# A change to a kernel

A Trainium2 kernel in raw Bass. Each change is traced through the code before it is run; then its result is given, and at the end why.

## The inputs

From the reference program:

~~~python
D_MODEL = 1024
BATCH = 1
SEQ = 1024
DEPTH = 1
RWKV_HEAD = 64
D_RWKV = D_MODEL // 2
N_RWKV_HEADS = D_RWKV // RWKV_HEAD
DECAY_LORA = 64
AAA_LORA = 64
GATE_LORA = 160
LN_X_EPS = 64e-5
D_CONV = D_MODEL // 2
CONV_WIDTH = 3
N_MEM = 256
N_XHEADS = 4
XHEAD_DIM = D_MODEL // N_XHEADS
D_FF = 4 * D_MODEL
RMS_EPS = 1e-6
SPLITS = (D_RWKV, D_RWKV, D_RWKV, DECAY_LORA, AAA_LORA, GATE_LORA,
          D_CONV, D_CONV, D_CONV,
          D_MODEL, D_MODEL)
D_IN = sum(SPLITS)
RWKV_COLS = 3 * D_RWKV + DECAY_LORA + AAA_LORA + GATE_LORA
CHUNK = 64
SB_BLOCK = 128
EPS = 1e-6
DN_HEADS = 4
DN_DK = 128
DN_DV = 128
DN_CONV = 4
SB_HEADS = 8
SB_DH = 64
DN_WIDTH = DN_HEADS * DN_DV
SB_WIDTH = SB_HEADS * SB_DH
N_BRANCH = 2
A_QKV1 = 2 * DN_HEADS * DN_DK + DN_WIDTH
A_Z1 = A_QKV1 + DN_WIDTH
A_B1 = A_Z1 + DN_HEADS
A_A1 = A_B1 + DN_HEADS
B_QKV1 = A_A1 + 3 * SB_WIDTH
B_Z1 = B_QKV1 + SB_WIDTH
G1 = B_Z1 + N_BRANCH * D_MODEL
PROJ_WIDTH = G1
_drawn_inputs = setup_inputs
def setup_inputs(seed=0):
    out = dict(first_inputs(seed))
    for name, value in second_inputs(seed + 1).items():
        if name != "x":
            out[name + "_2"] = value
    return out
def setup_inputs(seed=0):
    import zlib
    import numpy as np
    out = dict(_drawn_inputs(seed))
    spreads = {}
    factors = {'b_gate': 8.0,
     'w_lora_w': 8.0,
     'a0': 5.452,
     'k_k': 3.851,
     'k_a': 3.616,
     'ln_x_w': 3.795,
     'ln_x_b': 8.0,
     'norm_xattn': 8.0,
     'norm_mem': 6.83,
     'norm_gain_2': 4.627,
     'b_gate_2': 8.0,
     'dn_out_gain_2': 8.0,
     'sb_q_gain_2': 8.0,
     'sb_k_gain_2': 8.0}
    for name, (base, spread) in spreads.items():
        noise = np.random.default_rng([zlib.crc32(name.encode()), seed]).standard_normal(out[name].shape)
        drawn = base * np.exp(spread * noise) if base else spread * noise
        out[name] = __import__('jax').numpy.asarray(drawn.astype(out[name].dtype))
    for name, factor in factors.items():
        out[name] = (out[name] * factor).astype(out[name].dtype)
    return out
~~~

## The kernel

This version passes the check below. Parts that the changes do not touch are left out, as marked.

~~~python
from contextlib import ExitStack
import concourse.bass as bass
from concourse import mybir
F32 = mybir.dt.float32
F32R = mybir.dt.float32r
ALU = mybir.AluOpType
ACT = mybir.ActivationFunctionType
AX_X = mybir.AxisListType.X
P = 128
SEQ = 1024
HALF = 512
D = 1024
# ... lines 13 to 42 left out
    def wait(self, eng, value=None):
# ... lines 44 to 60 left out
class Weights:
    def __init__(self, core, sources, turns, shift=0):
        self.core, self.sources, self.turns, self.shift = core, sources, turns, shift
# ... lines 64 to 135 left out
    def multiply_early(self, pe, parts, hi, lo, before, banks=None):
# ... lines 137 to 187 left out
    def done(self, eng, i, u):
        eng.wait_ge(self.core.tile_done, self.t0 + i * self.per + (u + 1))
# ... lines 190 to 202 left out
    def __init__(self, c, name, weights, dst, gain=None):
        self.c, self.name, self.weights, self.dst = c, name, weights, dst
# ... lines 205 to 212 left out
    def round(self, act, k):
        c = self.c
        act.activation(self.dst[0][:, k], c.x[:, k], ACT.Copy, scale=self.gain(k)).then_inc(self.rounded, 1)
# ... lines 216 to 312 left out
    c.w_hi = sb("w_hi", [P, 3, KT, P], F32R)
# ... lines 314 to 356 left out
def add_product(c, name, weights, src, late=None):
# ... lines 358 to 362 left out
    with nc.Block() as block:
# ... lines 364 to 398 left out
        def _(dve):
            for k in range(KT):
                weights.done(dve, k // 2, k % 2)
# ... lines 402 to 414 left out
class LastProjection:
    def __init__(self, c, w, merged):
# ... lines 417 to 426 left out
        self.rounded, self.split, self.done, self.taken = (c.sem(f"last_{n}") for n in ("rounded", "split", "done", "taken"))
# ... lines 428 to 461 left out
    def run(self, out):
        c = self.c
        with c.nc.Block() as block:
# ... lines 465 to 491 left out
            def _(pe):
                for k in range(2, KT):
                    pe.wait_ge(self.split, k + 1)
                    for t in range(TILES):
                        last = self.products(pe, 0, k, t)
                        if k == KT - 1:
                            last.then_inc(self.done, 1)
                for t in range(TILES):
# ... lines 500 to 502 left out
                    last.then_inc(self.done, 1)
            @block.vector
            def _(dve):
                for n in range(2 * TILES):
                    t = n % TILES
                    dve.wait_ge(self.done, n + 1)
# ... lines 509 to 511 left out
HK = KT // 2
# ... lines 513 to 596 left out
    def round(self, act, o):
        if o >= self.total:
            return
        kind, unit, m, count = self.place(o)
        wait(act, self.used, o - RING + 1)
        at_unit, src = self.source(o)
        if kind == "pair" and m in self.SUMS:
            act.wait_ge(self.pooled, count + self.SUMS[m])
        else:
            self.wait_loaded(act, at_unit)
        act.copy(self.hi(o)[:], src).then_inc(self.rounded, 1)
# ... lines 608 to 641 left out
        w_hi, w_lo = self.hi(o), self.lo(o)
# ... lines 643 to 649 left out
    def plain_tile(self, pe, k, banks, hi, lo, before=None):
# ... lines 651 to 664 left out
    def multiply_early(self, pe, parts, hi, lo, before, banks=None):
# ... lines 666 to 701 left out
def xo_mlp(c, s, src, late):
# ... lines 703 to 716 left out
    formed = {n: c.sem(f"mlp_t{n}_formed") for n in (2, 3, 4)}
# ... lines 718 to 738 left out
    with nc.Block() as block:
# ... lines 740 to 760 left out
        def _(pe):
# ... lines 762 to 793 left out
            def down_first(g):
                o, done = s.down_op(g, 0), 8 * g
# ... lines 796 to 801 left out
                for k in range(HK):
                    for place, h in enumerate(down_halves(0)):
                        pe.wait_ge(hid_ready, done + (4, 4, 7 - h, 6 + 2 * (1 - h))[k] if k != 2 else done + (5, 7)[h])
# ... lines 805 to 824 left out
        def _(act):
            def scaled(n, j, bank):
                act.activation(ps[:, bank], c.x[:, HK + j, half[1]], ACT.Copy, scale=gain(HK + j)).then_inc(zed[n], 1)
            def round_t(n, t, j, bank):
                act.wait_ge(formed[n], j + 1)
# ... lines 830 to 943 left out
        def _(dve):
# ... lines 945 to 957 left out
            def form_t2(j):
# ... lines 959 to 961 left out
                less(j, 0, t2_bank[j]).then_inc(formed[2], 1)
            def form_t3(j):
                dve.wait_ge(zed[3], j + 1)
                less(j, 1, t3_bank[j]).then_inc(formed[3], 1)
            def form_t4(j):
                dve.wait_ge(t_split[2], j + 1)
                less(HK + j, 0, t2_bank[j]).then_inc(formed[4], 1)
            def split_t(n, t, j, bank):
                dve.wait_ge(t_rounded[n], j + 1)
                dve.tensor_tensor(t[1][:, j], ps[:, bank], t[0][:, j].bitcast(F32), ALU.subtract).then_inc(t_split[n], 1)
            def split_t4(j):
                split_t(4, t4, j, t2_bank[j])
            def split_t3(j):
                split_t(3, t3, j, t3_bank[j])
            for k in range(KT):
# ... lines 977 to 984 left out
                else:
# ... lines 986 to 992 left out
                    split_t(2, t2, j, t2_bank[j])
# ... lines 994 to 1093 left out
class LoraTail:
    def __init__(self, c, weights):
        self.c, self.weights = c, weights
    def act_copy(self, act, plain, mu):
        c = self.c
        self.weights.done(act, 0, 2)
# ... lines 1100 to 1109 left out
def rwkv_features(c):
# ... lines 1111 to 1114 left out
    weights = Weights(c, [lambda i, o=o: tile(i, 1, o) for o in order], CT)
# ... lines 1116 to 1148 left out
    def build(scan_in, tail):
        weights.begin()
        with nc.Block() as block:
# ... lines 1152 to 1243 left out
            def _(act):
# ... lines 1245 to 1258 left out
                def copy(i, n):
                    weights.done(act, i, n)
# ... lines 1261 to 1359 left out
def make_masks(c, pool, temp, masks, done):
# ... lines 1361 to 1374 left out
    for b in range(2):
        blk = slice(BLOCK * b, BLOCK * (b + 1))
        pool.tensor_copy(masks[blk, 0:PER_BLOCK], level[blk, 0:PER_BLOCK, blk]).then_inc(done, 1)
        for n, src in enumerate((c.ident, c.upper, c.upper_eq)):
            pool.tensor_copy(masks[blk, PER_BLOCK + n], src[blk, blk]).then_inc(done, 1)
# ... lines 1380 to 1428 left out
    for bank, buf, which in ((banks[1], t, 0), (banks[2], t_t, 1)):
# ... lines 1430 to 2100 left out
class HalfSums:
    def __init__(self, c, name, places, raw, banks, inplace=False):
# ... lines 2103 to 2110 left out
        self.formed, self.rounded, self.split = ({n: c.sem(f"{name}_t{n}_{what}") for n in (1, 2, 3, 4)}
                                                 for what in ("formed", "rounded", "split"))
# ... lines 2113 to 2116 left out
    def pool_form(self, pool, j):
# ... lines 2118 to 2123 left out
        pool.tensor_tensor(raw, raw, self.h(1, j, 0), ALU.subtract).then_inc(self.formed[1], 1)
    def first_split(self, eng, j):
        eng.wait_ge(self.rounded[1], j + 1)
        eng.tensor_tensor(self.t[1][1][:, j], self.raw[j % len(self.raw)][:], self.t[1][0][:, j].bitcast(F32), ALU.subtract).then_inc(self.split[1], 1)
# ... lines 2128 to 2130 left out
    def act_round(self, act, n, j):
        act.wait_ge(self.formed[{3: 2, 2: 4}.get(n, n)], j + 1)
        act.copy(self.t[n][0][:, j], self.raw[j % len(self.raw)][:] if n == 1 else self.c.ps[:, self.banks[n]]).then_inc(self.rounded[n], 1)
    def dve_form(self, dve, n, j):
# ... lines 2135 to 2139 left out
        else:
            dve.wait_ge(self.formed[3 if n == 2 else 2], j + 1)
# ... lines 2142 to 2152 left out
        ins.then_inc(self.formed[n], 1)
# ... lines 2154 to 2167 left out
    def multiply_early(self, pe, parts, hi, lo, before, banks=None):
# ... lines 2169 to 2174 left out
def first_gates(c, w_in, bias):
    nc, ps, name = c.nc, c.ps, "mix"
    gate_tile_of, conv_tile_of = tile_of(w_in, RWKV_COLS + 3 * D_RWKV), tile_of(w_in, RWKV_COLS)
    weights = EarlyPart(c, [lambda i, u=u: gate_tile_of(0, 1, u // 2 + (u % 2) * KT) for u in range(4)], 1)
    weights.slots = 2
    out = scratch(c, f"{name}_gates", [2, KT, P, SEQ])
    half = [slice(0, HALF), slice(HALF, SEQ)]
    def build(following):
# ... lines 2183 to 2199 left out
        gated, h12_read = c.sem(f"{name}_gated"), c.sem(f"{name}_h12_read")
# ... lines 2201 to 2222 left out
        with nc.Block() as block:
# ... lines 2224 to 2271 left out
            def _(pool):
# ... lines 2273 to 2278 left out
                weights.done(pool, 0, 2)
                s.pool_products(pool, 0, before_third=lambda: weights.done(pool, 0, 3))
# ... lines 2281 to 2287 left out
            def _(pe):
# ... lines 2289 to 2295 left out
                for u in range(4):
# ... lines 2297 to 2301 left out
                    elif u == 3:
                        between(u)(0)
                        weights.part(pe, out_banks, c.h_hi, c.h_lo, range(HK), u).then_inc(h12_read, 1)
# ... lines 2305 to 2346 left out
                        side.pe_spreads(pe, n)
                    s.product(pe, o + 5, ps[:, C], *b22, start=False).then_inc(s.used, 1)
                    pe.wait_ge(xcopied, 3 * p + 3)
                    s.product(pe, o + 6, ps[:, DD], *t.at(4), start=False, before=after_split(4)).then_inc(s.used, 1)
                for p in range(n_pairs):
                    pair(p)
                pe.wait_ge(free[1], n_pairs - n_gates)
                pe.wait_ge(free[2], n_pairs - n_gates)
                pe.wait_ge(side.split, 2 * CT)
                def before(k):
                    if k >= CT:
                        pe.wait_ge(split, (4, 4, 7, 8)[k - CT])
                following.multiply_early(pe, [([ps[:, 0], ps[:, 1]], range(CT)), ([ps[:, 2], ps[:, 3]], range(CT, KT))],
                                         c.br_hi, c.br_lo, before)
            @block.scalar
            def _(act):
                def gate_tile(u):
                    weights.done(act, 0, u)
                    for h in range(2):
                        wait(act, stored[2 * (u % 2) + h], 16 * (u // 2))
                    act.activation(sig[u % 2][:], ps[:, 2 * (u % 2):2 * (u % 2) + 2].rearrange("p b n -> p (b n)"), ACT.Sigmoid,
                                   bias=vec(c, bias, u // 2 + (u % 2) * KT)).then_inc(gated, 1)
                def finished(p, m):
                    if m == 1:
                        act.wait_ge(xadded, 2 * p + 2)
                    else:
                        act.wait_ge(s.used, s.PAIR_OPS * p + places[m][2] + 1)
                def gate_quarter(p, m):
                    n, h, product = places[m]
                    g, k = row(p, n)
                    finished(p, m)
                    act.wait_ge(stored[2 * n + h], 16 * (2 + p))
                    act.activation(sig[n][:, half[h]], ps[:, bank(p, m)], ACT.Sigmoid, bias=vec(c, bias, k + g * KT)).then_inc(gated, 1)
                def copy_quarter(p, m):
                    finished(p, m)
                    q = p - n_gates
                    wait(act, ended, q - q // 3)
                    act.copy(u_in[places[m][1]][:, 2:HALF + 2], ps[:, bank(p, m)]).then_inc(free[m], 1)
                def round_quarter(p, m):
                    n, h, product = places[m]
                    q = (p - n_gates) // 3
                    i = conv_at(p, n)[1]
                    act.wait_ge(made, 4 * q + m + 1)
                    act.copy(c.br_hi[:, CT + i, half[h]], y[:, i, half[h]]).then_inc(rounded, 1)
                def seed_u(p):
                    A, E, B, C, DD = banks(p)
                    act.wait_ge(s.used, s.PAIR_OPS * p + 1)
                    wait(act, xadded, 2 * p)
                    if p == 0:
                        act.wait_ge(gated, 4)
                    act.copy(ps[:, B], ps[:, A]).then_inc(xcopied, 1)
                def keep_fifth(p):
                    act.wait_ge(s.used, s.PAIR_OPS * p + 2)
                    wait(act, xadded, 2 * p)
                    act.copy(fifth[:], ps[:, banks(p)[1]]).then_inc(xcopied, 1)
                def seed_last(p):
                    A, E, B, C, DD = banks(p)
                    act.wait_ge(s.used, s.PAIR_OPS * p + 5)
                    if p <= n_gates:
                        act.wait_ge(gated, gates_until(p - 1, 3))
                    else:
                        act.wait_ge(free[3], p - n_gates)
                    act.copy(ps[:, DD], ps[:, B]).then_inc(xcopied, 1)
                act.wait_ge(c.x_spilled, 16 * KT)
                t.act_begin(act, 0)
                t.act_round(act, 3, 0)
                t.act_round(act, 2, 0)
                t.act_round(act, 4, 0)
                t.act_begin(act, 1)
                gate_tile(0)
                side.act_square(act, 0)
                t.act_round(act, 3, 1)
                t.act_round(act, 2, 1)
                side.act_root(act, 0)
                t.act_round(act, 4, 1)
                t.act_begin(act, 2)
                gate_tile(1)
                side.act_late(act, 0)
                side.act_square(act, 1)
                t.act_round(act, 3, 2)
# ... lines 2427 to 2449 stand in the diff
                        side.act_square(act, n)
                    seed_u(p)
                    s.round(act, o + 4)
                    keep_fifth(p)
                    if p == 1:
                        side.act_square(act, n)
                    if p > 1:
                        side.act_root(act, n)
                    s.round(act, o + 5)
                    if p == 1:
                        side.act_root(act, n)
                    s.round(act, o + 6)
                    if p == 0:
                        side.act_late(act, 1)
                    gate_quarter(p, 0)
                    s.round(act, o + 7)
                    if p == 0:
                        side.act_square(act, n)
                    seed_last(p)
                    if p == 0:
                        side.act_root(act, n)
                    s.round(act, o + 8)
                    if p:
                        side.act_late(act, n)
                    gate_quarter(p, 1)
                    s.round(act, o + 9)
                    gate_quarter(p, 2)
                    s.round(act, o + 10)
                    gate_quarter(p, 3)
                    if p == 0:
                        side.act_late(act, n)
                for p in range(n_gates, n_pairs):
                    o, last = s.PAIR_OPS * p, products_of(p)
                    seed_u(p)
                    s.round(act, o + 4)
                    keep_fifth(p)
                    s.round(act, o + 5)
                    s.round(act, o + 6)
                    if not last:
                        copy_quarter(p, 0)
                    s.round(act, o + 7)
                    if last:
                        round_quarter(p, 0)
                    seed_last(p)
                    s.round(act, o + 8)
                    if last:
                        round_quarter(p, 1)
                    s.round(act, o + 9)
                    if last:
                        round_quarter(p, 2)
                    else:
                        copy_quarter(p, 2)
                    s.round(act, o + 10)
                    if last:
                        round_quarter(p, 3)
            @block.vector
            def _(dve):
                v = c.v_steps
                def form(j, *which):
                    for n in which:
                        t.dve_form(dve, n, j)
                def split_t(j, *which):
                    for n in which:
                        t.dve_split(dve, n, j)
                def add_fifth(p):
                    A, E, B, C, DD = banks(p)
                    dve.wait_ge(s.used, s.PAIR_OPS * p + 3)
                    dve.wait_ge(xcopied, 3 * p + 2)
                    if p <= n_gates:
                        dve.wait_ge(gated, gates_until(p - 1, 2 if p else 3))
                    else:
                        dve.wait_ge(free[2], p - n_gates)
                    dve.tensor_tensor(ps[:, C], ps[:, B], fifth[:], ALU.add).then_inc(xadded, 1)
                def end_fifth(p):
                    A, E, B, C, DD = banks(p)
                    dve.wait_ge(s.used, s.PAIR_OPS * p + 5)
                    dve.wait_ge(xcopied, 3 * p + 3)
                    dve.tensor_tensor(ps[:, E], ps[:, B], fifth[:], ALU.add).then_inc(xadded, 1)
                def finished(p, m):
                    if m == 1:
                        dve.wait_ge(xadded, 2 * p + 2)
                    else:
                        dve.wait_ge(s.used, s.PAIR_OPS * p + places[m][2] + 1)
                def scale_u(p, m):
                    h = places[m][1]
                    finished(p, m)
                    dve.wait_ge(free[0 if h == 0 else 2], p - n_gates + 1)
                    ins = dve.tensor_tensor(u_in[h][:, 2:HALF + 2], u_in[h][:, 2:HALF + 2], ps[:, bank(p, m)], ALU.mult)
                    ins.then_inc(free[m], 1)
                    dve.wait_ge(free[m], p - n_gates + 1)
                def taps(p):
                    i, q = conv_at(p, 0)[1], (p - n_gates) // 3
                    dve.wait_ge(padded, 1)
                    if p == n_gates:
                        for sem in stored:
                            dve.wait_ge(sem, 16 * (2 + n_gates))
                        dve.wait_ge(side.split, 2 * CT)
                    v.mark(dve.tensor_copy(u_in[1][:, 0:2], u_in[0][:, HALF:HALF + 2]))
                    v.wait(dve)
                    for h in range(2):
                        u, acc = u_in[h], ps[:, 6 + h]
                        v.mark(dve.tensor_scalar(acc, u[:, 2:HALF + 2], vec(c, "conv_w", i + 2 * CT), None, ALU.mult))
                        for tap in (1, 0):
                            v.wait(dve)
                            ins = dve.scalar_tensor_tensor(out=acc if tap else y[:, i, half[h]], in0=u[:, tap:HALF + tap],
                                                           scalar=vec(c, "conv_w", i + tap * CT), in1=acc, op0=ALU.mult, op1=ALU.add)
                            v.mark(ins)
                    v.wait(dve)
                    dve.sem_inc(ended, 1)
                def gate_y(p, m):
                    n, h, product = places[m]
                    i = conv_at(p, n)[1]
                    finished(p, m)
                    dve.tensor_tensor(y[:, i, half[h]], y[:, i, half[h]], ps[:, bank(p, m)], ALU.mult).then_inc(made, 1)
                    dve.wait_ge(made, 4 * ((p - n_gates) // 3) + m + 1)
                    dve.sem_inc(free[m], 1)
                def split_y(p, m):
                    n, h, product = places[m]
                    q = (p - n_gates) // 3
                    i = conv_at(p, n)[1]
                    dve.wait_ge(rounded, 4 * q + m + 1)
                    dve.tensor_tensor(c.br_lo[:, CT + i, half[h]], y[:, i, half[h]], c.br_hi[:, CT + i, half[h]].bitcast(F32),
                                      ALU.subtract).then_inc(split, 1)
                dve.wait_ge(c.x_spilled, 16 * KT)
                dve.memset(u_in[0][:, 0:2], 0.0).then_inc(padded, 1)
                form(0, 3, 2, 4)
                split_t(0, 3, 2, 4)
                side.dve_centre(dve, 0)
                form(1, 3, 2, 4)
                split_t(1, 3, 2, 4)
                side.dve_invert(dve, 0)
                side.dve_apply(dve, 0)
                side.dve_finish(dve, 0)
# ... lines 2583 to 2593 stand in the diff
                    n = p + 2
                    if p:
                        side.dve_centre(dve, n)
                        add_fifth(p)
                        side.dve_invert(dve, n)
                        side.dve_apply(dve, n)
                        end_fifth(p)
                    else:
                        add_fifth(p)
                        side.dve_finish(dve, 1)
                        side.dve_centre(dve, n)
                        end_fifth(p)
                        side.dve_invert(dve, n)
                        side.dve_apply(dve, n)
                    side.dve_finish(dve, n)
                for p in range(n_gates, n_pairs):
                    add_fifth(p)
                    if products_of(p):
                        gate_y(p, 0)
                        end_fifth(p)
                        gate_y(p, 1)
                        split_y(p, 0)
                        gate_y(p, 2)
                        split_y(p, 1)
                        gate_y(p, 3)
                        split_y(p, 2)
                        split_y(p, 3)
                    else:
                        end_fifth(p)
                        scale_u(p, 1)
                        scale_u(p, 3)
                        taps(p)
    return weights, build
def pair_gates(c, name, w_in, first_column, bias):
    nc, ps = c.nc, c.ps
    tile = tile_of(w_in, first_column)
    weights = EarlyPart(c, [lambda i, u=u: tile(0, 1, u // 2 + (u % 2) * KT) for u in range(4)], 1, shift=1)
    weights.slots = 2
    out = scratch(c, f"{name}_gates", [2, KT, P, SEQ])
    half = [slice(0, HALF), slice(HALF, SEQ)]
    def build(side, late, following):
        nonlocal weights
        weights.begin()
        aux = (c.aux_base + 31) // 32 * 32
        x_base, tail_base = c.h_base - BRANCH, aux + 2 * BRANCH
        s = PairStream(c, name, [tile(0, 1, 2 * i + k + g * KT) for i in range(1, 4) for g in range(2) for k in range(2)],
                       ring=(2, 1, 4, 0, 3), shift=1)
        t = HalfSums(c, name, {1: x_base, 2: x_base + 16384, 3: aux + 16384, 4: aux + BRANCH + 16384}, (tail_base + 14336, tail_base + 16384),
                     banks={3: 5, 2: 6, 4: 7})
        sig = [tail(c, 6144 + 4096 * n, f"{name}_sig{n}", [P, SEQ]) for n in range(2)]
        fifth = tail(c, 18432, f"{name}_fifth", [P, HALF])
        factor = nc.alloc_sbuf_tensor_at(f"{name}_factor", [P, SEQ], F32, offset=c.w_base + 4096 * RING)
        factor_loaded, freed, gated = (c.sem(f"{name}_{n}") for n in ("factor_loaded", "freed", "gated"))
        stored = [c.sem(f"{name}_stored{n}") for n in range(4)]
        xcopied, xadded = c.sem(f"{name}_xcopied"), c.sem(f"{name}_xadded")
        A, E, B, C, DD = 4, 1, 2, 3, 0
        quarters = ((A, 0, 0, 3), (E, 1, 1, 4), (C, 0, 1, 5), (DD, 1, 0, 6))
        b11 = [lambda k, buf=buf: buf[:, k, half[0]] for buf in (c.h_hi, c.h_lo)]
        b21 = [lambda k, buf=buf: buf[:, HK + k, half[0]] for buf in (c.h_hi, c.h_lo)]
        b22 = [lambda k, buf=buf: buf[:, HK + k, half[1]] for buf in (c.h_hi, c.h_lo)]
        n_pairs = s.pairs
        where = lambda p: (1 + p // 2, p % 2)
        def row(p, n):
            i, g = where(p)
            return g, 2 * i + n
        with nc.Block() as block:
            @block.sync
            def _(sp):
                def store_tile(u):
                    sp.wait_ge(gated, u + 1)
                    for h in range(2):
                        sp.dma_start(out[u % 2, u // 2, :, half[h]], sig[u % 2][:, half[h]]).then_inc(stored[2 * (u % 2) + h], 16)
                def store_quarter(p, m):
                    bank, n, h, product = quarters[m]
                    g, k = row(p, n)
                    sp.wait_ge(gated, 4 + 4 * p + m + 1)
                    sp.dma_start(out[g, k, :, half[h]], sig[n][:, half[h]]).then_inc(stored[2 * n + h], 16)
                sp.dma_start(factor[:], late.row.broadcast_to([P, SEQ])).then_inc(factor_loaded, 16)
                side.load(sp, 0)
                for u in (2, 3):
# ... lines 2674 to 2697 left out
            def _(pool):
# ... lines 2699 to 2701 left out
                t.first_split(pool, 0)
                t.first_split(pool, 1)
# ... lines 2704 to 2706 left out
                t.first_split(pool, 2)
                t.first_split(pool, 3)
                weights.done(pool, 0, 2)
# ... lines 2710 to 2762 left out
            def _(act):
# ... lines 2764 to 2787 left out
                t.act_round(act, 3, 0)
                t.act_round(act, 1, 0)
                t.act_round(act, 2, 0)
                t.act_round(act, 4, 0)
                t.act_begin(act, 1)
                t.act_round(act, 1, 1)
                side.act_square(act, 0)
                t.act_round(act, 3, 1)
                side.act_root(act, 0)
                t.act_round(act, 2, 1)
                t.act_round(act, 4, 1)
# ... lines 2799 to 2801 left out
                t.act_round(act, 1, 2)
                gate_tile(1)
                t.act_round(act, 3, 2)
                t.act_round(act, 2, 2)
                t.act_round(act, 4, 2)
                t.act_begin(act, 3)
                side.act_square(act, 1)
                t.act_round(act, 1, 3)
# ... lines 2810 to 2813 left out
                t.act_round(act, 3, 3)
                side.act_late(act, 1)
                t.act_round(act, 2, 3)
                t.act_round(act, 4, 3)
                s.round(act, 2)
                weights.done(act, 0, 3)
# ... lines 2820 to 2847 left out
            def _(dve):
                def evict(u):
                    weights.done(dve, 0, u)
# ... lines 2851 to 2872 left out
                def form(j, *which):
                    for n in which:
                        t.dve_form(dve, n, j)
# ... lines 2876 to 2878 left out
                form(0, 3, 2, 4)
# ... lines 2880 to 2882 left out
                form(1, 3, 2, 4)
# ... lines 2884 to 2888 left out
                form(2, 3, 2, 4)
# ... lines 2890 to 2892 left out
                form(3, 3, 2)
                side.dve_apply(dve, 1)
                form(3, 4)
# ... lines 2896 to 2914 left out
def merge(c, name, w_a, w_b):
    nc = c.nc
    top, low = w_a.rearrange("(k p) n -> p k n", p=P), w_b.rearrange("(k p) n -> p k n", p=P)
    weights = Weights(c, [lambda i, u=u: tuple(w[:, :, bass.ds(i * (2 * P) + u * P, P)] for w in (top, low)) for u in range(2)],
                      KT // 2)
# ... lines 2920 to 2923 left out
    def build(following, x_back=False):
# ... lines 2925 to 2934 left out
        with nc.Block() as block:
# ... lines 2936 to 2998 left out
            def _(dve):
                def turn(i):
                    for u in range(2):
                        gate_a, gate_b = gates[u]
                        weights.done(dve, i, u)
# ... lines 3004 to 3023 left out
class Vectors:
# ... lines 3025 to 3029 left out
    def pieces(self, group):
        d = self.c.dram
        for name, n in VECTORS:
# ... lines 3033 to 3050 left out
            for k, (at_row, src) in enumerate(parts):
                done = 0
                while done < src.shape[0]:
                    s, q = divmod(at_row + done, P)
                    m = min(src.shape[0] - done, P - q)
                    w = src.shape[1]
                    first = k * 64 if name.startswith("sb_") else 0
                    if s == group:
                        yield self.rows[q:q + m, s, first:first + w], src[done:done + m, :]
                    done += m
# ... lines 3061 to 3170 left out
class MemoryKeys:
    TILES = 16
    RAW = 4
    def __init__(self, c, start):
# ... lines 3175 to 3184 left out
        self.rounded, self.split, self.done = c.sem("kv_rounded"), c.sem("kv_split"), c.sem("kv_done")
# ... lines 3186 to 3199 left out
    def round(self, act, j):
        act.wait_ge(self.loaded[j % self.RAW], 16 * (j // self.RAW + 1))
        wait(act, self.done, j - 2)
        act.copy(self.hi[j % 3][:], self.raw[j % self.RAW][:]).then_inc(self.rounded, 1)
# ... lines 3204 to 3207 left out
    def products(self, pe, j):
# ... lines 3209 to 3216 left out
        last.then_inc(self.done, 1)
# ... lines 3218 to 3274 left out
    def round(self, act, k):
        act.wait_ge(self.scaled, k + 1)
        act.copy(self.c.h_hi[:, k], self.whole[k % 2][:]).then_inc(self.rounded, 1)
# ... lines 3278 to 3281 left out
def start_to_loras(c):
# ... lines 3283 to 3298 left out
    weights = Weights(c, [lambda i, u=u: tile(i, 3, 12 + u) for u in range(3)], 1)
# ... lines 3300 to 3304 left out
    def build(following):
        weights.begin()
        with nc.Block() as block:
            @block.sync
            def _(sp):
# ... lines 3310 to 3324 left out
                sp.wait_ge(memory.done, 16)
# ... lines 3326 to 3337 left out
            def _(pool):
                start.pool(pool)
                pool.wait_ge(memory.done, 16)
# ... lines 3341 to 3364 left out
            def _(act):
# ... lines 3366 to 3373 left out
                for j in range(4, 16):
                    memory.round(act, j)
                    if j == 10:
                        act.wait_ge(norm.made, 1)
                        act.wait_ge(memory.done, 8)
# ... lines 3379 to 3387 left out
                act.wait_ge(memory.done, 16)
# ... lines 3389 to 3393 left out
                for u in range(2):
                    weights.done(act, 0, u)
# ... lines 3396 to 3438 left out
def queries(c):
    nc = c.nc
    weights = residual_weights(c, c.dram["w_q"][0])
# ... lines 3442 to 3445 left out
    def build(norm):
        with nc.Block() as block:
# ... lines 3448 to 3465 left out
            def _(dve):
                norm.dve_factor(dve)
                def turn(i):
                    for u in range(2):
                        weights.done(dve, i, u)
# ... lines 3471 to 3666 left out
def second_projections(c, late):
    nc, d = c.nc, c.dram
    w = d["w_in_2"][0]
    kinds, weights = SECOND_KINDS, late.weights
# ... lines 3671 to 3723 left out
    with nc.Block() as block:
# ... lines 3725 to 3951 left out
        def _(dve):
# ... lines 3953 to 3959 left out
            def take(n, i):
                u = kinds.index(n)
                weights.done(dve, i, u)
# ... lines 3963 to 4946 left out
~~~

## The check

Each version is built for the chip and then run in the instruction-level simulator with its race detector on. The run must end, and the outputs must be finite and agree with the reference within bounds. A version can fail by a data race, a semaphore race, a deadlock, NaN or inf, wrong values, a read of memory that it has not written, or a refusal by the build. The simulator fills memory that was never written with NaN and refuses most reads of bytes that still belong to an earlier tile.

## Change 1, to the kernel above

~~~diff
--- before.py
+++ after.py
@@ -2427,23 +2427,23 @@
                 t.act_round(act, 2, 2)
                 t.act_round(act, 4, 2)
                 t.act_begin(act, 3)
+                weights.done(act, 0, 2)
+                for m in (0, 1):
+                    s.round(act, m)
+                act.wait_ge(h12_read, 1)
+                for j in range(HK - 1):
+                    act.wait_ge(t.formed[3], j + 1)
+                    t.act_round(act, 1, j)
                 side.act_root(act, 1)
                 gate_tile(2)
-                for m in (0, 1):
-                    s.round(act, m)
-                for j in range(HK):
-                    if j == 0:
-                        act.wait_ge(h12_read, 1)
-                    if j == HK - 1:
-                        t.act_round(act, 3, 3)
-                    act.wait_ge(t.formed[3], j + 1)
-                    t.act_round(act, 1, j)
+                t.act_round(act, 3, 3)
+                t.act_round(act, 1, 3)
                 t.act_round(act, 2, 3)
-                t.act_round(act, 4, 3)
                 weights.done(act, 0, 3)
                 s.round(act, 2)
                 gate_tile(3)
                 s.round(act, 3)
+                t.act_round(act, 4, 3)
                 for p in range(n_gates):
                     o, n = s.PAIR_OPS * p, p + 2
                     if p > 1:
@@ -2583,11 +2583,15 @@
                 side.dve_centre(dve, 1)
                 form(2, 3, 2, 4)
                 split_t(2, 3, 2, 4)
-                form(3, 3, 2, 4)
-                split_t(3, 3, 2)
-                for j in range(HK):
-                    t.first_split(dve, j)
-                split_t(3, 4)
+                form(3, 3)
+                t.first_split(dve, 0)
+                t.first_split(dve, 1)
+                form(3, 2)
+                t.first_split(dve, 2)
+                form(3, 4)
+                t.first_split(dve, 3)
+                split_t(3, 2)
+                split_t(3, 3, 4)
                 side.dve_invert(dve, 1)
                 side.dve_apply(dve, 1)
                 for p in range(n_gates):
~~~

### Trace

1. The diff by hunk.
 - ACT: `weights.done(act, 0, 2)` and `s.round` 0 and 1 move ahead of `side.act_root(act, 1)` and `gate_tile(2)`. These touch `tile_done`, the pair ring's hi slots, banks 0 and 1, and `gated`.
 - ACT: `h12_read` is waited once, then T1 rounds for j = 0, 1, 2. T3, T1 and T2 rounds for j = 3 follow `gate_tile(2)`. The T4 round moves behind `s.round(act, 3)`.
 - DVE: the j = 3 forms interleave with `first_split` 0 to 3. Splits of T2, T3 and T4 for j = 3 come last. Semaphores are `formed`, `rounded` and `split`; buffers are `t[n]`, `raw` and the T PSUM banks.

2. Counts. The old ACT code made T1 rounds j = 0..3 and one j = 3 round each of 3, 2 and 4. The new code makes 3 + 1 T1 rounds and the same three others. DVE still has three forms, four first splits and three splits for j = 3. Every semaphore total is unchanged: `rounded[n]`, `split[n]` and `formed[n]` reach 4.

3. Do `s.round` 0 and 1 overwrite a weight slot still being read? Formerly `gate_tile(2)` came first and contained `weights.done(act, 0, u)` with u = 2. The hunk adds exactly that wait ahead of the rounds. `s.round(act, 2)` still sits behind `weights.done(act, 0, 3)`. The waits on used are for 0 - RING + 1 and 1 - RING + 1, neither depending on new work. Slot reuse is ordered as before.

4. Is T1 written while its place is still read? The removed loop had `act.wait_ge(h12_read, 1)` at j = 0 and `formed[3] >= j + 1` for each j. The new loop keeps both for j = 0, 1, 2. For j = 3 the explicit `formed[3] >= 4` is gone. Just ahead on ACT stands `t.act_round(act, 3, 3)`, which waits on `formed[{3: 2, 2: 4}.get(n, n)]`, that is `formed[2] >= 4`. The DVE form of T2 itself executes `dve.wait_ge(self.formed[3 if n == 2 else 2], j + 1)`, so `formed[2] = 4` implies `formed[3] = 4` through a real semaphore wait. `formed[1] >= 4` stays inside the T1 round. The dropped wait is covered.

5. Can `first_split` on DVE write too early? `first_split(0)` waits `rounded[1] >= 1`, whose increment follows ACT's `h12_read` wait, `formed[3] >= 1` and `formed[1] >= 1`. It writes column j = 0 only, while the pending `form(3, 2)` and `form(3, 4)` work on j = 3. `first_split(3)` comes after all three forms. No pending form shares its column.

6. Does the cross wait between ACT and DVE close a cycle?
 - DVE `form(3, 3)` needs ACT's `act_begin(act, 3)`, which is ahead of the changed block.
 - ACT: tile 2 done, s.round 0 and 1, `h12_read`, then T1 rounds with `formed[3]` at 1, 2, 3. Those come from j = 0..2 forms, already made. `rounded[1]` becomes 3.
 - DVE: `first_split(0)` and (1) need 1 and 2; `form(3, 2)` makes `formed[2]` = 4; `first_split(2)` needs 3, which is there; `form(3, 4)` makes `formed[4]` = 4; `first_split(3)` waits for 4.
 - ACT: T3 round needs `formed[2]` 4, available. T1 round 3 makes `rounded[1]` 4. T2 round needs `formed[4]` 4, available before `first_split(3)`.
 - DVE: `split_t(3, 2)` and then T3 proceed; T4 waits for ACT's last round.
 This chain advances.

7. Could raw buffer reuse stall the T1 rounds? In the old order `split_t(3, 3, 2)` needed `rounded[2]` = 4, which ACT issued only after all four T1 rounds, and every `first_split` stood behind that. Thus all four `formed[1]` increments had to arrive with no T1 split made. Forming T1 does not depend on `split[1]`, so reuse cannot stall here.

8. Does `h12_read` depend on something now behind it? PE increments it on `weights.part(..., range(HK), u)` with u = 3. Tile 3 lands in banks 2 and 3 by the gate's `2 * (u % 2)`, freed by `gate_tile(1)`, which is earlier. `act_root(act, 1)` and `gate_tile(2)` did precede the wait formerly and now follow it. The bank 0/1 result of tile 2 is not needed by tile 3. The PE lines before the part, including `between`, are left out, so a dependency there cannot be excluded; none is printed.

9. Does delaying T4's round block itself? Ahead of it stand `weights.done(act, 0, 3)`, `s.round` 2 and 3, and `gate_tile(3)`. Tile 3 uses h operands and no T buffer in the printed `weights.part`. `s.round(act, 3)` asks used for 3 - RING + 1, with RING five by the ring tuple elsewhere, hence nothing. `pool_products` waits tile 3 only. The first T4 consumer printed is product `o + 6`, with `before=after_split(4)`. ACT reaches `seed_u(0)`, which waits on products, only after the T4 round. DVE's `dve_invert(1)` is later, but its user `act_late(act, 1)` is in pair 0. No circle appears.

10. PSUM bank conflicts. The Trainium skill's PSUM page says any two engines on one bank and quadrant at once collide, reads included. ACT reads T3's bank after `formed[2]`, when DVE has finished reading it to make T2. ACT reads T2's bank after `formed[4]`. DVE splits read a bank only after its `rounded` count. The T4 round may overlap the T2 or T3 split, which are other banks. These pairs remain ordered.

11. Does PE rely on a lost implied order? `gated` = 3 still implies `act_root(act, 1)`, since root stays directly ahead of `gate_tile(2)`. `s.rounded` no longer implies it, and `split[1]` = 4 no longer implies the j = 3 splits of T3 and T2. PE's guards on banks for the first products are left out; the printed `after_split(4)` names its own T. The printed use waits on its own split; nothing printed relies on the old order.

12. No new operand, shape or allocation appears, and repeated waits on `tile_done` are monotone. The riskiest new access is the T1 round of j = 3 over its in-place column without its own `formed[3]` wait, closed by `formed[2] >= 4` in the T3 round directly before it. Remaining doubt lies in the unprinted PE waits. The forecast is a pass.

Verdict before the run: it passes the check (chance of passing: 79 in 100).

### Result

The version passed the check. It also gave the right result on a Trainium2 chip.

## Why change 1 passed

A near version failed with a data race:

~~~text
RaceCondition: Single-core race (core 0)
WRITE(gate_op_hi0_6567) without proper synchronization with prior op READ(w_hi) which is PE instruction #4239, but this WRITE is only synchronized with PE instructions through #4235.
Prior Instruction I-7218 :  PE Matmult out=[dt.float32@ps_set+512:[[4096, 128], [1, 512]]] in=[dt.float32r@h_lo_set+2560:[[8192, 128], [1, 512]], dt.float32r@w_hi_set+256:[[3072, 128], [1, 128]]] start_tensor_calc=False stop_tensor_calc=False tile_size=(128, 128) tile_position=(0, 0) 
[cut]
~~~

From that version to this one:

~~~diff
--- before.py
+++ after.py
@@ -2428,4 +2428,5 @@
                 t.act_round(act, 4, 2)
                 t.act_begin(act, 3)
+                weights.done(act, 0, 2)
                 for m in (0, 1):
                     s.round(act, m)
@@ -2588,7 +2589,7 @@
                 form(3, 2)
                 t.first_split(dve, 2)
+                form(3, 4)
                 t.first_split(dve, 3)
                 split_t(3, 2)
-                form(3, 4)
                 split_t(3, 3, 4)
                 side.dve_invert(dve, 1)
~~~

The easiest place to break is `s.round(act, m)` for m = 0 and 1, which now run before `gate_tile(2)`. `s.round` writes the pair stream's hi slot. Its printed waits are on ring use and on either the operand's load or, for some pair operations, Pool's sum; none names the early weights. In the passing kernel, `gate_tile(2)` stood first and contained `weights.done(act, 0, u)`, here with u = 2. The change adds `weights.done(act, 0, 2)` in its place.

The near version lacked that line. Its message names the WRITE of `gate_op_hi0_6567` against a PE read of `w_hi`, ordered only through PE #4235 while the read is #4239. The read's operands are `w_hi_set+256` (slot 0, k = 2), `h_lo_set+2560` (k = 2, second half) and `ps_set+512` (bank 1). That fits tile 2, whose result lies in banks 0 and 1. The writer is likely `s.round(act, 0)`. The rule comes from the message: a write over bytes that PE reads must be ordered after that read.

The second hunk closes a different risk. ACT's T2 round waits `formed[4] >= 4`. In the near version `form(3, 4)` stood behind `split_t(3, 2)`, which likely waits for that round, so a deadlock was likely too (not run; the split's body is left out). Now `form(3, 4)` comes first.

The trace in hindsight. The forecast was right, and step 3 decided it by naming the added `weights.done(act, 0, 2)`. Step 6 traced the ACT and DVE chain, including `formed[4]` before the T2 split. Step 9's "`pool_products` waits tile 3 only" fits the call's printed argument but is incomplete as an account of Pool: `weights.done(pool, 0, 2)` stands before the call, so Pool waits for tile 2 and then tile 3. The conclusion is unaffected. Steps 5, 6 and 10 rest partly on the left-out bodies of the form and split helpers, steps 8 and 11 on unprinted PE waits, and step 9 takes RING as five from another function. The pass settles those doubts for the simulator, and the correct chip result agrees.

To carry over. When operand rounds move ahead of a consumer that held the weights-done wait, check that the same tile's wait moves with them, because the new stream's slots can overlay weights that PE still reads.
